# A change to a kernel

A Trainium2 kernel in Tile. Each change is traced through the code before it is run; then its result is given, and at the end why.

## The inputs

From the reference program:

~~~python
D_MODEL = 1024
BATCH = 1
SEQ = 512
DEPTH = 2
GRID_W = 64
CTX_LEN = 256
BRANCH_W = 512
NA_HEADS = 8
NA_DH = BRANCH_W // NA_HEADS
NA_WIN_R = 8
NA_WIN_C = 16
DA_HEADS = 4
DA_DH = 64
DA_VD = 2 * DA_DH
DA_QK = DA_HEADS * 2 * DA_DH
GM_GROUPS = 4
GM_CHUNK = 128
GM_GW = BRANCH_W // GM_GROUPS
N_BRANCH = 3
N_EXPERTS = 16
EC_CAPACITY = 2
EXPERT_FF = 1024
Q_BLOCK = 128
ROPE_THETA = 10000.0
ROPE_AXIS = DA_DH // 2
N_MOD = 6
EPS = 1e-6
KV_SIZES = (BRANCH_W, BRANCH_W, DA_QK, DA_HEADS * DA_VD)
Q_SIZES = (BRANCH_W, DA_QK, BRANCH_W, BRANCH_W, N_BRANCH * D_MODEL)
KV_COLS = sum(KV_SIZES)
PROJ_COLS = KV_COLS + sum(Q_SIZES)
kernel_name = "hybrid_na_diff_gmlp_ec_block"
_drawn_inputs = setup_inputs
def setup_inputs(seed: int = 0) -> dict:
    key = jax.random.key(seed)
    ks = jax.random.split(key, 32)
    f32 = jnp.float32
    def nrm(k, shape, scale):
        return jax.random.normal(k, shape, f32) * scale
    D = D_MODEL
    return {
        "x": nrm(ks[0], (BATCH, SEQ, D), 1.0),
        "c": nrm(ks[1], (BATCH, D), 1.0),
        "ctx": nrm(ks[2], (BATCH, CTX_LEN, D), 1.0),
        "c_ctx": nrm(ks[3], (D,), 1.0),
        "w_ada": nrm(ks[4], (DEPTH, D, N_MOD * D), 0.5 * D ** -0.5),
        "b_ada": nrm(ks[5], (DEPTH, N_MOD * D), 0.02),
        "g_norm1": 1.0 + nrm(ks[6], (DEPTH, D), 0.05),
        "g_norm2": 1.0 + nrm(ks[7], (DEPTH, D), 0.05),
        "w_in": nrm(ks[8], (DEPTH, D, PROJ_COLS), D ** -0.5),
        "na_rpb": nrm(ks[9], (DEPTH, NA_HEADS, 2 * NA_WIN_R - 1, 2 * NA_WIN_C - 1), 0.1),
        "da_lam_q1": nrm(ks[10], (DEPTH, DA_DH), 0.1),
        "da_lam_k1": nrm(ks[11], (DEPTH, DA_DH), 0.1),
        "da_lam_q2": nrm(ks[12], (DEPTH, DA_DH), 0.1),
        "da_lam_k2": nrm(ks[13], (DEPTH, DA_DH), 0.1),
        "da_subln_g": 1.0 + nrm(ks[14], (DEPTH, DA_VD), 0.05),
        "gm_ln_g": 1.0 + nrm(ks[15], (DEPTH, BRANCH_W), 0.05),
        "gm_ln_b": nrm(ks[16], (DEPTH, BRANCH_W), 0.02),
        "gm_w_s": nrm(ks[17], (DEPTH, GM_GROUPS, GM_CHUNK, GM_CHUNK), GM_CHUNK ** -0.5),
        "gm_b_s": 1.0 + nrm(ks[18], (DEPTH, GM_GROUPS, GM_CHUNK), 0.1),
        "w_branch": nrm(ks[19], (DEPTH, N_BRANCH, BRANCH_W, D), BRANCH_W ** -0.5),
        "w_out": nrm(ks[20], (DEPTH, D, D), D ** -0.5),
        "w_router": nrm(ks[21], (DEPTH, D, N_EXPERTS), D ** -0.5),
        "w_e1": nrm(ks[22], (DEPTH, N_EXPERTS, D, EXPERT_FF), D ** -0.5),
        "w_e3": nrm(ks[23], (DEPTH, N_EXPERTS, D, EXPERT_FF), D ** -0.5),
        "w_e2": nrm(ks[24], (DEPTH, N_EXPERTS, EXPERT_FF, D), EXPERT_FF ** -0.5),
        "g_final": 1.0 + nrm(ks[25], (D,), 0.05),
    }
def setup_inputs(seed=0):
    import zlib
    import numpy as np
    out = dict(_drawn_inputs(seed))
    spreads = {}
    factors = {'g_norm1': 2.838,
     'g_norm2': 3.796,
     'na_rpb': 8.0,
     'da_lam_q1': 6.356,
     'da_lam_k1': 8.0,
     'da_lam_q2': 25.567,
     'da_lam_k2': 3.178,
     'da_subln_g': 5.892,
     'gm_ln_g': 5.93,
     'gm_ln_b': 8.0,
     'gm_b_s': 3.165}
    for name, (base, spread) in spreads.items():
        noise = np.random.default_rng([zlib.crc32(name.encode()), seed]).standard_normal(out[name].shape)
        drawn = base * np.exp(spread * noise) if base else spread * noise
        out[name] = jnp.asarray(drawn.astype(out[name].dtype))
    for name, factor in factors.items():
        out[name] = (out[name] * factor).astype(out[name].dtype)
    return out
~~~

## The kernel

This version passes the check below. Parts that the changes do not touch are left out, as marked.

~~~python
import math
from contextlib import ExitStack
import numpy as np
import concourse.bass as bass
import concourse.tile as tile
from concourse import mybir
from concourse.masks import make_identity
F32 = mybir.dt.float32
F32R = mybir.dt.float32r
BF16 = mybir.dt.bfloat16
I32 = mybir.dt.int32
U32 = mybir.dt.uint32
AF = mybir.ActivationFunctionType
ALU = mybir.AluOpType
AX = mybir.AxisListType
PSUM = bass.MemoryType.PSUM
DRAM = bass.MemoryType.DRAM
P = 128
D = 1024
KD = D // P
NLAT = 512
NCTX = 256
DEPTH = 2
NEXP = 16
FF = 1024
CAPL = 2 * NLAT // NEXP
CAPC = 2 * NCTX // NEXP
BW = 512
EPS = 1e-6
NEG = -1e30
GRID = 64
KSTART = (0, 128, 256, None)
def fr(ap):
    return ap.bitcast(F32)
class Ctx:
    def __init__(self, **kw):
        self.__dict__.update(kw)
class Filler:
    def __init__(self, side, dense, sparse):
        self.q, self.side, self.ended, self.us = [], list(side), set(), 0.0
        self.dense, self.sparse = 1.0 / dense, 1.0 / sparse
        self.rate = self.dense
        self.left, self.pumps, self.carry = 0.0, 1, 0.0
    def push(self, name, gen, us=0.0):
        self.q.append((name, gen))
        self.left += us
    def plan(self, us, pumps):
        self.left, self.pumps, self.carry = us, pumps, 0.0
# ... lines 49 to 62 left out
    def finish(self, name):
        while name not in self.ended:
            self.step()
    def run(self, us):
        while us > 0 and self.q:
            us -= self.step()
    def pump(self):
        self.carry += max(self.left, 0.0) / max(self.pumps, 1)
        self.pumps -= 1
        self.rate = self.sparse
        while self.carry > 0 and self.q:
            self.carry -= self.step()
        self.rate = self.dense
    def done(self):
        assert not self.q
        while self.side:
            self.side.pop(0)()
def interleave(a, b):
    gens = [a, b]
    while gens:
        for g in list(gens):
            try:
                yield next(g)
            except StopIteration:
                gens.remove(g)
class Trunk:
    def __init__(self, tc, es, t):
        self.tc, self.nc, self.t = tc, tc.nc, t
        self.sb = es.enter_context(tc.tile_pool(name="sb", bufs=1))
        self.ps = es.enter_context(tc.tile_pool(name="ps", bufs=1, space=PSUM))
        self.dr = es.enter_context(tc.tile_pool(name="dr", bufs=1, space=DRAM))
        self.uid = 0
        self.early = {}
    BUFS = {"h": 12, "m": 4, "y": 4, "v": 4, "k3": 4, "q": 2, "tg": 3, "w2": 4, "e": 4, "raw": 5, "w": 6, "st": 24, "tk": 8}
    def tl(self, shape, dt, tag):
        self.uid += 1
        return self.sb.tile(shape, dt, tag=tag, bufs=self.BUFS[tag], name=f"{tag}_{self.uid}")
    def const(self, shape, dt, name):
        return self.sb.tile(shape, dt, tag=name, bufs=1, name=name)
    def p1(self, shape):
        self.uid += 1
        return self.ps.tile(shape, F32, tag="p1", bufs=4, name=f"p1_{self.uid}")
    def p2(self, shape):
        self.uid += 1
        return self.ps.tile(shape, F32, tag="p2", bufs=2, name=f"p2_{self.uid}")
    def st(self, w=1):
        return self.tl([P, w], F32, "st")
    def dram(self, shape, name):
        return self.dr.tile(shape, F32, tag=name, bufs=1, name=name)
    def load_w(self, key, tag="raw"):
        raw = self.tl([P, 1024], F32, tag)
        src = self.t[key[0]]
        for i in key[1:]:
            src = src[i]
        self.nc.sync.dma_start(raw, src)
        return raw
    def split_w(self, raw):
        nc = self.nc
        hi = self.tl([P, 1024], F32R, "w")
        nc.scalar.copy(hi, fr(raw))
        lo = self.tl([P, 1024], F32R, "w")
        nc.vector.tensor_sub(lo, fr(raw), fr(hi))
        return hi, lo
    def wchunk(self, *key):
        raw = self.early.pop(key, None)
        return self.split_w(self.load_w(key) if raw is None else raw)
    def rstd(self, ss, n):
        nc = self.nc
        v = self.st()
        nc.vector.tensor_scalar(v, ss, 1.0 / n, EPS, op0=ALU.mult, op1=ALU.add)
        r = self.st()
        nc.gpsimd.tensor_tensor(out=r, in0=v, in1=self.mhalf, op=ALU.pow)
        return r
    def row_bcast(self, cols, tag="tg"):
        nc = self.nc
        ps = self.p2([P, D])
        for k in range(KD):
            nc.tensor.transpose(ps[:, k * P:(k + 1) * P], cols[:, k:k + 1].to_broadcast([P, P]), self.ident)
        out = self.tl([P, D], F32, tag)
        nc.scalar.copy(out, ps)
        return out
    def setup(self):
        nc, t = self.nc, self.t
        self.ident = self.const([P, P], F32, "ident")
        make_identity(nc, self.ident)
        self.mhalf = self.const([P, 1], F32, "mhalf")
        nc.vector.memset(self.mhalf, -0.5)
        craw = self.st(2 * KD)
        nc.sync.dma_start(craw, t["ccT"])
        self.cs = self.const([P, KD, 2], F32, "cs")
        nc.scalar.activation(self.cs.rearrange("p k v -> p (k v)"), craw, AF.Silu)
        self.cb = [self.row_bcast(self.cs[:, :, v], "raw") for v in range(2)]
        self.bada = self.const([P, DEPTH, 48], F32, "bada")
        nc.scalar.dma_start(self.bada, t["b_ada"])
        self.gn = self.const([P, 2, DEPTH, KD], F32, "gn")
        nc.scalar.dma_start(self.gn, t["g_norm"])
        self.mod = {}
        for key, w in ((("lat", 0), 48), (("ctx", 0), 48), (("lat", 1), 48), (("ctx", 1), 16)):
            self.mod[key] = self.const([P, w], F32, f"mod{key[0]}{key[1]}")
        self.x1d = [self.dram([NLAT + NCTX, D], "x1a"), self.dram([NLAT, D], "x1b")]
        self.h2d = [self.dram([NLAT + NCTX, D], "h2a"), self.dram([NLAT, D], "h2b")]
        self.kd = {br: self.dram([4, P, 2, NCTX], f"kd{br}") for br in "ab"}
        self.vd = {br: self.dram([2, P, BW], f"vd{br}") for br in "ab"}
        self.gate = self.const([96, NEXP], F32, "gate")
        self.idx = self.const([96, NEXP], I32, "idx")
# ... lines 168 to 188 left out
    def ada_first(self):
        nc, t = self.nc, self.t
        acc = self.p2([2, D])
        xps = []
        for k in range(KD):
            self.ada_tile(0, k, "v")
            raw = self.load_w(("w_ada0", k), "m")
            for q in range(2):
                nc.tensor.matmul(acc[:, q * 512:(q + 1) * 512], lhsT=self.cs[:, k, :],
                                 rhs=fr(raw)[:, q * 512:(q + 1) * 512], start=(k == 0), stop=(k == KD - 1))
            if k == 1:
                xn = self.load_norm(t["ctx"], 0, 2, "y")
            if k == 5:
                xps = [self.xpose(xn, NCTX, d, 2) for d in range(0, KD, 2)]
        rows = self.tl([2, D], F32, "e")
        nc.scalar.copy(rows[:, :512], acc[:, :512])
        nc.vector.tensor_copy(rows[:, 512:], acc[:, 512:])
        tp = self.p2([P, 8, 2])
        for j in range(8):
            nc.tensor.transpose(tp[:, j, :], rows[:, j * P:(j + 1) * P], self.ident[:2, :2])
        for v, s in enumerate(("lat", "ctx")):
            nc.vector.tensor_copy(self.mod[s, 0][:, 8:16], tp[:, :, v])
        self.ada_bias(0, 0, 16)
        return xps
    def ada_tile(self, l, j, tag="raw"):
        nc = self.nc
        raw = self.load_w(("w_adaT", l, j), tag)
        vs = [(0, "lat")] + ([(1, "ctx")] if l == 0 or j < 16 else [])
        dump = self.tl([P, 1024], BF16, "w2")
        for v, s in vs:
            nc.vector.scalar_tensor_tensor(out=dump, in0=fr(raw), scalar=1.0, in1=self.cb[v],
                                           op0=ALU.mult, op1=ALU.mult, accum_out=self.mod[s, l][:, j:j + 1])
    def ada_bias(self, l, j0, j1):
        nc = self.nc
        for s in ("lat", "ctx"):
            e = min(j1, 16) if (s == "ctx" and l == 1) else j1
            if e > j0:
                m = self.mod[s, l][:, j0:e]
                nc.vector.tensor_add(m, m, self.bada[:, l, j0:e])
    def ab(self, s, l, which):
        nc = self.nc
        m = self.mod[s, l]
        o = 24 * which
        a = self.const([P, KD], F32, f"modA{s}{l}{which}")
        nc.vector.scalar_tensor_tensor(out=a, in0=m[:, o + 8:o + 16], scalar=1.0, in1=self.gn[:, which, l, :],
                                       op0=ALU.add, op1=ALU.mult)
        return a, m[:, o:o + 8]
    def norm_tile(self, x):
        nc = self.nc
        dump = self.tl([P, D], BF16, "w2")
        ss = self.st()
        nc.scalar.activation(dump, x, AF.Square, accum_out=ss)
        nc.vector.tensor_scalar_mul(x, x, self.rstd(ss, D))
    def pages(self, n):
        if n == NLAT:
            return [self.tl([P, 2, n], F32R, "h") for _ in range(KD)]
        pp = [self.tl([P, 2, 2, n], F32R, "h") for _ in range(KD // 2)]
        return [v[:, i] for v in pp for i in range(2)]
    def xpose(self, xn, n, d0, nd):
        ps = self.p1([P, nd, n])
        for j in range(nd):
            for i in range(n // P):
                self.nc.tensor.transpose(ps[:, j, i * P:(i + 1) * P], xn[i][:, (d0 + j) * P:(d0 + j + 1) * P], self.ident)
        return ps
    def mod_split(self, ps, a, b, d, hd, n):
        nc = self.nc
        tmp = self.tl([P, n], F32, "w2")
        nc.scalar.activation(tmp, ps, AF.Identity, scale=a[:, d:d + 1], bias=b[:, d:d + 1])
        (nc.scalar.copy if d % 2 else nc.vector.tensor_copy)(hd[:, 0, :], tmp)
        nc.vector.tensor_sub(hd[:, 1, :], tmp, fr(hd[:, 0, :]))
    def g_hT(self, xn, n, ab, h, xps=None):
        a, b = ab
        h.extend(self.pages(n))
        nd = NLAT // n
        for d0 in range(0, KD, nd):
            ps = xps[d0 // nd] if xps else self.xpose(xn, n, d0, nd)
            for j in range(nd):
                self.mod_split(ps[:, j, :], a, b, d0 + j, h[d0 + j], n)
            yield 0.5
    PAIRS = ((0, 0), (0, 1), (1, 0))
    def g_proj(self, w, h, n, ps):
        nc = self.nc
        for k in range(KD):
            for i, (a, b) in enumerate(self.PAIRS):
                nc.tensor.matmul(ps, lhsT=w[a][:, k * P:(k + 1) * P], rhs=h[k][:, b, :],
                                 start=(k == 0 and i == 0), stop=(k == KD - 1 and i == 2))
            yield 3 * n / 2400
# ... lines 276 to 288 left out
    def split_ps(self, hi, lo, ps, scale=1.0):
        nc = self.nc
        nc.scalar.activation(hi, ps, AF.Copy, scale=scale)
        nc.vector.scalar_tensor_tensor(out=lo, in0=ps, scalar=scale, in1=fr(hi), op0=ALU.mult, op1=ALU.subtract)
    def split_k(self, K, cols, src):
        nc = self.nc
        for h in range(2):
            own, other = slice(64 * h, 64 * h + 64), slice(64 - 64 * h, 128 - 64 * h)
            nc.scalar.copy(K[h][own, cols], src[own])
            nc.vector.tensor_tensor(out=K[h][other, cols], in0=src[own], in1=fr(K[h][own, cols]), op=ALU.subtract)
    def split_q(self, Q, segs, src, scale):
        nc = self.nc
        for h in range(2):
            own, other = slice(64 * h, 64 * h + 64), slice(64 - 64 * h, 128 - 64 * h)
            for d, s0, w in segs:
                x, hi = src[own, s0:s0 + w], Q[own, h, d:d + w]
                nc.scalar.activation(hi, x, AF.Copy, scale=scale)
                nc.vector.scalar_tensor_tensor(out=Q[own, 2, d:d + w], in0=x, scalar=scale, in1=fr(hi),
                                               op0=ALU.mult, op1=ALU.subtract)
            nc.scalar.dma_start(fr(Q[other, h, :]), fr(Q[own, h, :]))
    def g_values(self, c, br, c0):
        nc, t = self.nc, self.t
        l, n, hc = c.l, c.n, c.hc
        V = [self.tl([P, 2, BW], F32, "v") for _ in range(3 if c.lat else 1)]
        V = [v[:, i, :] for v in V for i in range(2)]
        c.V[br] = V
        if c.lat and hc is None:
            for i in range(2):
                nc.sync.dma_start(V[4 + i], self.vd[br][i])
        def place(vt, m, base, g):
            tp = self.p1([P, m // P, P])
            for i in range(m // P):
                nc.tensor.transpose(tp[:, i, :], vt[:, i * P:(i + 1) * P], self.ident)
            for i in range(m // P):
                nc.scalar.copy(V[base + i][:, g * P:(g + 1) * P], tp[:, i, :])
# ... lines 324 to 337 left out
        if not c.lat:
            for i in range(2):
                nc.sync.dma_start(self.vd[br][i], V[i])
    def g_keys(self, c, br, idx, w, K):
        nc = self.nc
        if not c.lat:
            for a in range(2):
                nc.sync.dma_start(self.kd[br][idx, :, a], fr(K[a][:, :NCTX]))
        elif c.hc is None:
            for a in range(2):
                nc.sync.dma_start(fr(K[a][:, NLAT:]), self.kd[br][idx, :, a])
        else:
            ps = self.p1([P, NCTX])
            yield from self.g_proj(w, c.hc, NCTX, ps)
            self.split_k(K, slice(NLAT, 768), ps)
    def g_qk(self, c, br, idx):
# ... lines 354 to 358 left out
        K = [self.tl([P, 768 if c.lat else NCTX], F32R, "k3") for _ in range(2)]
# ... lines 360 to 367 left out
        Q = self.tl([P, 3, n], F32R, "q")
# ... lines 369 to 376 left out
    def g_gates(self, c, br, j):
        nc, t = self.nc, self.t
        if j % 2 == 0:
            c.tg[br, j // 2] = self.tl([P, 2, c.n], F32, "tg")
        wg = self.wchunk("w_in", c.l, (12, 32, 48)[br] + j)
        gps = self.p1([P, c.n])
        yield from self.g_proj(wg, c.h, c.n, gps)
        nc.scalar.activation(c.tg[br, j // 2][:, j % 2, :], gps, AF.Tanh, scale=0.5)
# ... lines 385 to 417 left out
    def ytiles(self, n):
        if n == NLAT:
            return [self.tl([P, 2, n], F32R, "y") for _ in range(4)]
        yy = [self.tl([P, 2, 2, n], F32R, "y") for _ in range(2)]
        return [v[:, i] for v in yy for i in range(2)]
    def scores(self, ps, Q, h, qs, k):
        nc = self.nc
        rows = slice(64 * h, 64 * h + 64)
        nc.tensor.matmul(ps, lhsT=Q[:, h, qs], rhs=k, start=True, stop=False)
        nc.tensor.matmul(ps, lhsT=Q[rows, 2, qs], rhs=k[rows], start=False, stop=True)
# ... lines 428 to 449 left out
    def neighbourhood(self, c, F):
        nc, t = self.nc, self.t
        l, n, lat = c.l, c.n, c.lat
# ... lines 453 to 455 left out
        W = nt * P
        st = {}
        ypsd = {}
        def pre(u):
            pr, b = u
            if b == 0:
                F.finish(("kqa", pr))
        def S(u):
            pr, b = u
            K, Q = c.KQ["a", pr]
# ... lines 466 to 514 left out
        def T(u):
            pr_t, pT = st[u]
            for hh in range(2):
                tps = self.p1([P, W])
                for j in range(nt):
                    nc.tensor.transpose(tps[:, j * P:(j + 1) * P], pr_t[hh][:, j * P:(j + 1) * P], self.ident)
                nc.scalar.copy(pT[hh], tps)
        def PV(u):
# ... lines 523 to 525 left out
            V = c.V["a"]
# ... lines 527 to 535 left out
        def post(u):
            pr, b = u
            if b < nb - 1:
                return
            yps = ypsd[pr]
            if lat:
                self.split_ps(y[pr][:, 0, 64:], y[pr][:, 1, 64:], yps[:, :448])
                self.split_ps(y[pr][:, 0, :64], y[pr][:, 1, :64], yps[:, 448:])
            else:
                self.split_ps(y[pr][:, 0, :], y[pr][:, 1, :], yps)
        self.pipeline(F, [(pr, b) for pr in range(4) for b in range(nb)], pre, S, soft, T, PV, post)
        return y
    def rope(self, c, ps, scale):
        nc = self.nc
        t1 = self.tl([P, NLAT], F32, "w2")
        nc.vector.scalar_tensor_tensor(out=t1, in0=ps, scalar=scale, in1=c.rope[:, 0, :], op0=ALU.mult, op1=ALU.mult)
        t2 = self.tl([P, NLAT], F32, "w2")
        for g in range(4):
            src = slice(32 * g, 32 * g + 32)
            d = g ^ 1
            nc.vector.scalar_tensor_tensor(out=t2[32 * d:32 * d + 32, :], in0=ps[src, :], scalar=scale,
                                           in1=c.rope[src, 1, :], op0=ALU.mult, op1=ALU.mult)
        nc.vector.tensor_add(t1, t1, t2)
        return t1
    def differential(self, c, F, y):
        nc, t = self.nc, self.t
        l, n, lat = c.l, c.n, c.lat
# ... lines 563 to 566 left out
        def pre(u):
            hd, b = u
            if b == 0:
                F.finish(("kqb", hd))
        def S(u):
            hd, b = u
            K, Q = c.KQ["b", hd]
            qs = slice(b * P, (b + 1) * P)
            pss = []
            for m in range(2):
                ps = self.p2([P, nk])
                if lat:
                    self.scores(ps[:, n:], Q, m, qs, K[m][:, n:])
                self.scores(ps[:, :n], Q, m, qs, K[m][:, :n])
                pss.append(ps)
            st[u] = pss
        def soft(u):
# ... lines 584 to 597 left out
            nc.vector.scalar_tensor_tensor(out=rat, in0=sm[0], scalar=self.neglam[:, l:l + 1], in1=rc[1],
                                           op0=ALU.mult, op1=ALU.mult)
            nc.vector.scalar_tensor_tensor(out=ex[0], in0=ex[1], scalar=rat, in1=ex[0], op0=ALU.mult, op1=ALU.add)
            st[u] = [ex[0], rc[0]]
        def T(u):
            ex, rc = st[u]
            pT = self.tl([P, nk], F32, "e")
            for g in range(0, nt, 3):
                w = min(3, nt - g)
                tps = self.p1([P, w * P])
                for j in range(w):
                    nc.tensor.transpose(tps[:, j * P:(j + 1) * P], ex[:, (g + j) * P:(g + j + 1) * P], self.ident)
                nc.scalar.copy(pT[:, g * P:(g + w) * P], tps)
            st[u] = [pT, rc]
        def PV(u):
# ... lines 613 to 615 left out
            V = c.V["b"]
            ops = self.p1([P, P])
            for j in range(nt):
                nc.tensor.matmul(ops, lhsT=pT[:, j * P:(j + 1) * P], rhs=V[j][:, hd * P:(hd + 1) * P],
                                 start=(j == 0), stop=(j == nt - 1))
            on = self.tl([P, P], F32, "w2")
            ss = self.st()
            nc.scalar.activation(on, ops, AF.Square, scale=rc, accum_out=ss)
# ... lines 624 to 628 left out
        def post(u):
            hd, b = u
            qs = slice(b * P, (b + 1) * P)
            F.finish("mergeA")
            if not y:
                y.extend(self.ytiles(n))
            ot = self.p1([P, P])
            nc.tensor.transpose(ot, st[u], self.ident)
            g = self.subg[:, l:l + 1]
            nc.scalar.activation(y[hd][:, 0, qs], ot, AF.Copy, scale=g)
            nc.vector.scalar_tensor_tensor(out=y[hd][:, 1, qs], in0=ot, scalar=g, in1=fr(y[hd][:, 0, qs]),
                                           op0=ALU.mult, op1=ALU.subtract)
        self.pipeline(F, [(hd, b) for hd in range(4) for b in range(nb)], pre, S, soft, T, PV, post)
        return y
    def g_gmlp_v(self, c):
        nc, t = self.nc, self.t
        l, n, lat = c.l, c.n, c.lat
# ... lines 646 to 650 left out
        def place(vt, g):
            tp = self.p1([P, nch, P])
            for i in range(nch):
                sl = slice(i, n, 4) if lat else slice(i * P, (i + 1) * P)
                nc.tensor.transpose(tp[:, i, :], vt[:, sl], self.ident)
            for i in range(nch):
                nc.scalar.copy(vn[i][:, g * P:(g + 1) * P], tp[:, i, :])
        def norm(x):
            bs = self.st(6)
            nc.vector.bn_stats(bs, x)
            mv = self.st(2)
            nc.vector.bn_aggr(mv, bs)
            r = self.rstd(mv[:, 1:2], 1)
            nc.vector.tensor_scalar(x, x, mv[:, 0:1], r, op0=ALU.subtract, op1=ALU.mult)
            nc.vector.tensor_mul(x, x, lnr[:, 0, :])
            nc.vector.tensor_add(x, x, lnr[:, 1, :])
        prev = None
        for g in range(4):
            w = self.wchunk("w_in", l, 40 + g)
            ps = self.p1([P, n])
            yield from self.g_proj(w, c.h, n, ps)
            vt = self.tl([P, n], F32, "w2")
            nc.scalar.activation(vt, ps, AF.Gelu_apprx_tanh)
            if prev is not None:
                place(*prev)
                yield 0.1 * nch
            prev = (vt, g)
        place(*prev)
        yield 0.1 * nch
        c.vn = vn
        c.norms = [lambda x=x: norm(x) for x in vn]
    def g_gmlp_u(self, c, y):
        nc, t = self.nc, self.t
        l, n, lat = c.l, c.n, c.lat
# ... lines 685 to 692 left out
        for g in range(4):
            w = self.wchunk("w_in", l, 44 + g)
            ups = self.p1([P, n])
            yield from self.g_proj(w, c.h, n, ups)
            uu = self.tl([P, 2, n], F32, "e")
            u, mb = uu[:, 0, :], uu[:, 1, :]
            nc.scalar.activation(u, ups, AF.Gelu_apprx_tanh)
            mx = self.p1([P, nch, P])
            for ch in range(nch):
                nc.tensor.matmul(mx[:, ch, :], lhsT=c.vn[ch][:, g * P:(g + 1) * P], rhs=ws[:, g, :], start=True, stop=True)
            yield 0.2 * nch
            mbv = mb.rearrange("p (c i) -> p c i", c=nch)
            nc.vector.tensor_tensor(out=mbv, in0=mx, in1=bs[:, g, :][:, None, :].to_broadcast([P, nch, P]), op=ALU.add)
            if lat:
                uv = u.rearrange("p (i c) -> p c i", c=nch)
                nc.vector.tensor_mul(uv, uv, mbv)
            else:
                nc.vector.tensor_mul(u, u, mb)
            nc.scalar.copy(y[g][:, 0, :], u)
            nc.vector.tensor_sub(y[g][:, 1, :], u, fr(y[g][:, 0, :]))
    def g_rope(self, c):
        if c.lat:
            c.rope = self.tl([P, 2, NLAT], F32, "v")
            self.nc.sync.dma_start(c.rope, self.t["rope"])
        yield from self.g_qk(c, "b", 0)
    def mix(self, c, F, first, last=None):
        u = 24 * c.n / 2400
        uk = u + (24 * NCTX / 2400 if c.hc is not None else 0)
        c.F = F
        F.push(("kqa", 0), first)
# ... lines 723 to 735 left out
        for i in range(1, 4):
            kq = self.g_qk(c, "b", i)
            F.push(("kqb", i), interleave(kq, c.mid) if i == 3 and c.mid is not None else kq)
            for j in (0, 1) if i == 1 else (2, 3) if i == 2 else (4, 5):
                F.push(("gb", j), self.g_gates(c, 1, j))
# ... lines 741 to 748 left out
        F.push("gu", self.g_gmlp_u(c, yC))
        F.finish("gu")
        mc = self.g_merge(c, 2, yC)
        F.push("mergeC", mc if last is None else interleave(mc, last))
        F.finish("mergeC")
        F.done()
    def out_ctx(self, c):
        nc, t = self.nc, self.t
        xt = [self.tl([P, D], F32, "y") for _ in range(2)]
        for i in range(2):
            nc.sync.dma_start(xt[i], t["ctx"][i * P:(i + 1) * P, :])
        gt = self.row_bcast(self.mod["ctx", 0][:, 16:24])
        for half in range(2):
            hs = slice(half * BW, (half + 1) * BW)
            for i, ps in enumerate(self.natural(("w_outc", 0), c.mh, NCTX, half)):
                tmp = self.tl([P, BW], F32, "w2")
                nc.vector.tensor_mul(tmp, ps, gt[:, hs])
                nc.vector.tensor_add(xt[i][:, hs], xt[i][:, hs], tmp)
        for i in range(2):
            nc.sync.dma_start(self.x1d[0][NLAT + i * P:NLAT + (i + 1) * P, :], xt[i])
    def load_router(self, l):
        wr = self.tl([P, KD, NEXP], F32, "tk")
        self.nc.sync.dma_start(wr, self.t["w_router"][l])
        return wr
    def route_setup(self, s, l, rtag):
        nc = self.nc
        n = NLAT if s == "lat" else NCTX
        a, b = self.ab(s, l, 1)
        wr = self.load_router(l)
        wra = self.tl([P, KD, NEXP], F32, "tk")
        nc.vector.tensor_tensor(out=wra, in0=wr, in1=a[:, :, None].to_broadcast([P, KD, NEXP]), op=ALU.mult)
        ps = self.p1([P, NEXP])
        for d in range(KD):
            nc.tensor.matmul(ps, lhsT=b[:, d:d + 1].to_broadcast([P, P]), rhs=wr[:, d, :], start=(d == 0), stop=(d == KD - 1))
        b0 = self.tl([P, NEXP], F32, "tk")
        nc.vector.tensor_copy(b0, ps)
        return Ctx(n=n, l=l, wra=wra, b0=b0, a2=self.row_bcast(a, rtag), b2=self.row_bcast(b, rtag),
                   work=self.tl([NEXP, n], F32, "k3" if s == "lat" else "w2"), base=0 if s == "lat" else NLAT, xT={}, r={}, aff={})
    def route_T(self, R, i, x):
        nc = self.nc
        dump = self.tl([P, D], BF16, "w2")
        ss = self.st()
        nc.scalar.activation(dump, x, AF.Square, accum_out=ss)
        R.r[i] = self.rstd(ss, D)
        R.xT[i] = []
        for g in range(2):
            ps = self.p1([P, 4, P])
            for j in range(4):
                d = 4 * g + j
                nc.tensor.transpose(ps[:, j, :], x[:, d * P:(d + 1) * P], self.ident)
            o = self.tl([P, 4, P], F32, "w2")
            (nc.vector.tensor_copy if g else nc.scalar.copy)(o, ps)
            R.xT[i].append(o)
    def route_L(self, R, i):
        nc = self.nc
        xT = R.xT.pop(i)
        lg = self.p1([P, NEXP])
        for d in range(KD):
            nc.tensor.matmul(lg, lhsT=xT[d // 4][:, d % 4, :], rhs=R.wra[:, d, :], start=(d == 0), stop=(d == KD - 1))
        t = self.tl([P, NEXP], F32, "tk")
        nc.vector.scalar_tensor_tensor(out=t, in0=lg, scalar=R.r[i], in1=R.b0, op0=ALU.mult, op1=ALU.add)
        nm = self.st()
        nc.vector.tensor_reduce(out=nm, in_=t, axis=AX.X, op=ALU.max, negate=True)
        sm = self.st()
        nc.scalar.activation(t, t, AF.Exp, bias=nm, accum_out=sm)
        nc.vector.reciprocal(sm, sm)
        nc.vector.tensor_scalar_mul(t, t, sm)
        R.aff[i] = t
    def route_M(self, R, i):
        nc = self.nc
        t = R.aff.pop(i)
        ap_ = self.p1([NEXP, P])
        nc.tensor.transpose(ap_, t, self.ident)
        if R.n == NCTX:
            nc.vector.tensor_copy(R.work[:, i * P:(i + 1) * P], ap_)
            return
        src = ap_.rearrange("p (c j m) -> p m j c", j=2, m=4)
        dst = R.work.rearrange("p (m j c) -> p m j c", j=2, c=GRID)
        for j in range(2):
            if i:
                nc.vector.tensor_copy(dst[:, :, j, 16 * i - 8:16 * i + 8], src[:, :, j, :])
            else:
                nc.vector.tensor_copy(dst[:, :, j, 56:64], src[:, :, j, 0:8])
                nc.vector.tensor_copy(dst[:, :, j, 0:8], src[:, :, j, 8:16])
    def route_h2(self, R, i, x, out):
        nc = self.nc
        nc.vector.scalar_tensor_tensor(out=out, in0=x, scalar=R.r[i], in1=R.a2, op0=ALU.mult, op1=ALU.mult)
        (nc.gpsimd if R.n == NLAT else nc.vector).tensor_tensor(out=out, in0=out, in1=R.b2, op=ALU.add)
        r0 = R.base + i * P
        nc.sync.dma_start(self.h2d[R.l][r0:r0 + P, :], out)
    def g_topk(self, work, n):
        nc = self.nc
        cap = CAPL if n == NLAT else CAPC
        v = self.tl([NEXP, cap], F32, "tk")
        ix = self.tl([NEXP, cap], U32, "tk")
        for r in range(cap // 8):
            s = slice(8 * r, 8 * r + 8)
            nc.vector.max(v[:, s], work)
            nc.vector.max_index(ix[:, s], v[:, s], work)
            nc.vector.match_replace(work, v[:, s], work, -1.0)
            yield 0.0
        ixf = self.tl([NEXP, cap], F32, "tk")
        if n == NLAT:
            a = self.tl([NEXP, cap], U32, "tk")
            nc.vector.tensor_scalar(a, ix, 8, None, op0=ALU.add)
            nc.vector.tensor_scalar(a, a, 63, 3, op0=ALU.bitwise_and, op1=ALU.logical_shift_left)
            b = self.tl([NEXP, cap], U32, "tk")
            nc.vector.tensor_scalar(b, ix, 4, 4, op0=ALU.logical_shift_right, op1=ALU.bitwise_and)
            nc.vector.tensor_scalar(ix, ix, 7, None, op0=ALU.logical_shift_right)
            nc.vector.tensor_tensor(out=a, in0=a, in1=b, op=ALU.bitwise_or)
            nc.vector.tensor_tensor(out=ixf, in0=a, in1=ix, op=ALU.add)
            rows = slice(0, 64)
        else:
            nc.vector.tensor_scalar(ixf, ix, float(NLAT), None, op0=ALU.add)
            rows = slice(64, 96)
        tp = self.p1([P, 2, NEXP])
        for i, src in enumerate((ixf, v)):
            nc.tensor.transpose(tp[:cap, i, :], src, self.ident[:NEXP, :NEXP])
        nc.vector.tensor_copy(self.idx[rows, :], tp[:cap, 0, :])
        nc.vector.tensor_copy(self.gate[rows, :], tp[:cap, 1, :])
        yield 0.2
    def g_route_ctx(self, c):
        nc = self.nc
        xs = [self.tl([P, D], F32, "h") for _ in range(2)]
        for i in range(2):
            nc.sync.dma_start(xs[i], self.x1d[0][NLAT + i * P:NLAT + (i + 1) * P, :])
        R = self.route_setup("ctx", 0, "h")
        yield 3.4
        for i in range(2):
            self.route_T(R, i, xs[i])
            yield 0.9
        for i in range(2):
            self.route_L(R, i)
            yield 1.7
            self.route_h2(R, i, xs[i], xs[i])
        yield 0.0
        for i in range(2):
            self.route_M(R, i)
            yield 0.1
        tk = self.g_topk(R.work, NCTX)
        c.F.side[:0] = [lambda: next(tk, None)] * 6
    def tail_lat(self, c, src):
        nc, t = self.nc, self.t
        l, n = c.l, NLAT
        x1d = self.x1d[l]
        xt = [self.tl([P, D], F32, "y") for _ in range(4)]
        for i in range(4):
            nc.sync.dma_start(xt[i], src[i * P:(i + 1) * P, :])
        R = self.route_setup("lat", l, "q")
        gt = self.row_bcast(self.mod["lat", l][:, 16:24])
        self.gt2(l)
        banks = []
        for i in range(2):
            banks.append([self.p1([P, BW]) for _ in range(2)])
        for i in range(2):
            ps = self.p2([P, 2, BW])
            banks.append([ps[:, 0, :], ps[:, 1, :]])
        def mm(k, i, hf, w):
            for p, (a, b) in enumerate(self.PAIRS):
                nc.tensor.matmul(banks[i][hf], lhsT=c.mh[k][:, a, i * P:(i + 1) * P],
                                 rhs=w[b][:, hf * BW:(hf + 1) * BW],
                                 start=(k == 0 and p == 0), stop=(k == KD - 1 and p == 2))
        def residual(i, hf):
            hs = slice(hf * BW, (hf + 1) * BW)
            tmp = self.tl([P, BW], F32, "w2")
            nc.vector.tensor_mul(tmp, banks[i][hf], gt[:, hs])
            nc.vector.tensor_add(xt[i][:, hs], xt[i][:, hs], tmp)
# ... lines 916 to 923 left out
        def h2(i):
            self.route_h2(R, i, xt[i], self.tl([P, D], F32, "m"))
        for i in range(4):
            for hf in range(2):
                for j, w in enumerate(ws):
                    mm(KD - held + j, i, hf, w)
                residual(i, hf)
# ... lines 931 to 942 left out
        self.route_M(R, 3)
        tk = self.g_topk(R.work, n)
        next(tk)
        h2(2)
        h2(3)
        for _ in tk:
            pass
        self.moe_load(11)
    def gt2(self, l):
        nc = self.nc
        self.gtr = self.row_bcast(self.mod["lat", l][:, 40:48])
        if l == 0:
            ps = self.p2([P, D])
            for k in range(KD):
                nc.tensor.transpose(ps[:, k * P:(k + 1) * P], self.mod["ctx", l][:, 40 + k:41 + k].to_broadcast([P, P]),
                                    self.ident)
            nc.scalar.copy(self.gtr[64:96, :], ps[64:96, :])
    MTAGS = ["e"] * 4 + ["raw"] * 5 + ["h"] * 12 + ["m"] * 4 + ["y"] * 4
    MFIRST = ["v", "tg"] + MTAGS + ["tg", "q"]
    def moe_start(self, l):
        src = []
        for e in range(-1, NEXP):
            if e + 1 < NEXP:
                src += [("w_e1", l, e + 1, k) for k in range(KD)]
            if e >= 0:
                src += [("w_e2", l, e, k) for k in range(KD)]
            if e + 1 < NEXP:
                src += [("w_e3", l, e + 1, k) for k in range(KD)]
        self.msrc, self.mraw, self.mi = src, [], 0
        self.moe_load(24)
    def moe_load(self, cnt):
        for _ in range(cnt):
            if self.mi < len(self.msrc):
                i = self.mi - len(self.MFIRST)
                tag = self.MTAGS[i % len(self.MTAGS)] if i >= 0 else self.MFIRST[self.mi]
                self.mraw.append(self.load_w(self.msrc[self.mi], tag))
                self.mi += 1
    def moe_w(self, key):
        if not self.mraw:
            self.moe_load(1)
        assert self.msrc[self.mi - len(self.mraw)] == key
        w = self.split_w(self.mraw.pop(0))
        if len(self.mraw) < 28:
            self.moe_load(1)
        return w
    def experts(self, l):
        nc = self.nc
        M = 96 if l == 0 else 64
        src, dst = self.h2d[l], self.x1d[l]
        def mm_set(ps, xt, name, e, mid=None):
            for k in range(KD):
                if k == 4 and mid is not None:
                    mid()
                w = self.moe_w((name, l, e, k))
                for i, (a, b) in enumerate(self.PAIRS):
                    for hf in range(2):
                        nc.tensor.matmul(ps[:, hf * 512:(hf + 1) * 512], lhsT=xt[a][:, k, :M],
                                         rhs=w[b][:, hf * 512:(hf + 1) * 512],
                                         start=(k == 0 and i == 0), stop=(k == KD - 1 and i == 2))
        state, got = {}, {}
        def gather(e):
            if e < NEXP:
                got[e] = self.tl([M, D], F32, "v")
                nc.gpsimd.indirect_dma_start(out=got[e], out_offset=None, in_=src[:, :],
                                             in_offset=bass.IndirectOffsetOnAxis(ap=self.idx[:M, e:e + 1], axis=0))
        def rows_T(x, tag):
            if tag == "q":
# ... lines 1010 to 1013 left out
            for g in range(2):
                tp = self.p1([P, 4, M])
                for j in range(4):
                    k = 4 * g + j
                    nc.tensor.transpose(tp[:, j, :], x[:, k * P:(k + 1) * P], self.ident[:M, :M])
                s = slice(4 * g, 4 * g + 4)
                nc.scalar.copy(o[0][:, s, :M], tp)
                nc.vector.tensor_sub(o[1][:, s, :M], tp, fr(o[0][:, s, :M]))
            return o
        def stage_x(e):
            if e < NEXP:
                state["x", e] = rows_T(got.pop(e), "k3")
        def stage_h(e):
            if e >= 0:
                state["h", e] = rows_T(state.pop(("s", e)), "q")
        def stage_1(e):
            ps = self.p2([M, FF])
            mm_set(ps, state["x", e], "w_e1", e, lambda: stage_h(e - 1))
            s1 = state["s", e] = self.tl([M, FF], F32, "v")
            nc.scalar.activation(s1, ps, AF.Silu)
        def stage_3(e):
            ps = self.p2([M, FF])
            mm_set(ps, state.pop(("x", e)), "w_e3", e, lambda: stage_x(e + 1))
            s1 = state["s", e]
            nc.vector.tensor_mul(s1, s1, ps)
        def stage_2(e):
            ps = self.p2([M, D])
            mm_set(ps, state.pop(("h", e)), "w_e2", e)
            y = self.tl([M, D], F32, "tg")
            nc.vector.scalar_tensor_tensor(out=y, in0=ps, scalar=self.gate[:M, e:e + 1], in1=self.gtr[:M, :],
                                           op0=ALU.mult, op1=ALU.mult)
            nc.gpsimd.indirect_dma_start(out=dst[:, :], out_offset=bass.IndirectOffsetOnAxis(ap=self.idx[:M, e:e + 1], axis=0),
                                         in_=y, in_offset=None, compute_op=ALU.add)
        gather(0)
        gather(1)
        stage_x(0)
        stage_1(0)
        stage_3(0)
        for e in range(NEXP):
            if e + 1 < NEXP:
                stage_1(e + 1)
            else:
                stage_h(e)
            gather(e + 2)
            stage_2(e)
            if e + 1 < NEXP:
                stage_3(e + 1)
    def load_norm(self, src, r0, nt, tag):
        xs = [self.tl([P, D], F32, tag) for _ in range(nt)]
        for i, x in enumerate(xs):
            self.nc.sync.dma_start(x, src[r0 + i * P:r0 + (i + 1) * P, :])
        for x in xs:
            self.norm_tile(x)
        return xs
    def run(self):
        nc, t = self.nc, self.t
        self.setup()
        xps = self.ada_first()
        new = lambda l, s, n, hc=None, mid=None: Ctx(l=l, lat=s == "lat", n=n, nch=n // P, hc=hc, V={}, KQ={}, tg={}, h=[], mid=mid)
        c0 = new(0, "ctx", NCTX)
        for _ in self.g_hT(None, NCTX, self.ab("ctx", 0, 0), c0.h, xps):
            pass
        self.lam_setup()
        F = Filler([lambda j=j: self.ada_tile(0, j) for j in range(16, 24)], 8.0, 16.0)
        c1 = new(0, "lat", NLAT)
        def g_lat():
            xs = self.load_norm(t["x"], 0, 2, "m") + self.load_norm(t["x"][2 * P:], 0, 2, "v")
            yield 0.0
            yield from self.g_hT(xs, NLAT, self.ab("lat", 0, 0), c1.h)
        self.mix(c0, F, self.g_qk(c0, "a", 0), g_lat())
        self.ada_bias(0, 16, 24)
        self.out_ctx(c0)
        side = [lambda j=j: self.ada_tile(0, j) for j in range(24, 48)]
        side.append(lambda: self.ada_bias(0, 24, 48))
        side += [lambda j=j: self.ada_tile(1, j) for j in range(24)]
        side.append(lambda: self.ada_bias(1, 0, 24))
        F = Filler(side, 4.0, 13.0)
        c1.mid = self.g_route_ctx(c1)
        self.mix(c1, F, self.g_qk(c1, "a", 0))
        self.tail_lat(c1, t["x"])
        self.experts(0)
        for i in (4, 5, 0, 1):
            self.early["w_in", 1, i] = self.load_w(("w_in", 1, i))
        c2 = new(1, "lat", NLAT, [])
        xs = self.load_norm(self.x1d[0], 0, 4, "y")
        xc = self.load_norm(self.x1d[0], NLAT, 2, "m")
        for _ in self.g_hT(xs, NLAT, self.ab("lat", 1, 0), c2.h):
            pass
        first = interleave(self.g_hT(xc, NCTX, self.ab("ctx", 1, 0), c2.hc), self.g_qk(c2, "a", 0))
        self.cb = [self.row_bcast(self.cs[:, :, 0], "raw")]
        side = [lambda j=j: self.ada_tile(1, j) for j in range(24, 48)]
        side.append(lambda: self.ada_bias(1, 24, 48))
        self.mix(c2, Filler(side, 6.0, 16.0), first)
        self.tail_lat(c2, self.x1d[0])
        self.experts(1)
        gf = self.tl([P, D], F32, "tg")
        nc.sync.dma_start(gf, t["g_final"].partition_broadcast(P))
        for i in range(4):
            x = self.tl([P, D], F32, "y")
            nc.sync.dma_start(x, self.x1d[1][i * P:(i + 1) * P, :])
            dump = self.tl([P, D], BF16, "w2")
            ss = self.st()
            nc.scalar.activation(dump, x, AF.Square, accum_out=ss)
            nc.vector.scalar_tensor_tensor(out=x, in0=x, scalar=self.rstd(ss, D), in1=gf, op0=ALU.mult, op1=ALU.mult)
            nc.scalar.dma_start(t["out"][i * P:(i + 1) * P, :], x)
def lat_order():
    i = np.arange(NLAT)
    c = (i // 8 - 8) % GRID
    s = i % 8
    r = 2 * (s % 4) + s // 4
    return r, c
def blocks(w):
    k, n = w.shape
    return w.reshape(k // P, P, n // P, P).transpose(2, 1, 0, 3).reshape(n // P, P, k)
def rows2(w):
    k, n = w.shape
    return w.reshape(k // (2 * P), 2, P, n).transpose(0, 2, 1, 3).reshape(k // (2 * P), P, 2 * n)
def layout(inp):
    f = np.float32
    r, c = lat_order()
    perm = r * GRID + c
    a = {}
    a["x"] = inp["x"][0][perm]
# ... lines 1137 to 1169 left out
    i = np.arange(P)
    pos = (i % 2) * GRID + (i // 2 - 8) % GRID
    ws, bs = inp["gm_w_s"], inp["gm_b_s"]
    a["gm_w_lat"] = ws[:, :, pos][:, :, :, pos].transpose(0, 3, 1, 2)
# ... lines 1174 to 1176 left out
    tiles = [np.arange(128 * j, 128 * j + 128) for j in range(4)]
    kt = [(0, 1), (1, 2), (2, 3), (0, 3)]
    nr, ncol = 15, 31
    idx = np.full((P, 4, 256), nr * ncol, dtype=np.int64)
    for b in range(4):
        qi = (64 + 128 * b + np.arange(128)) % NLAT
        ki = np.concatenate([tiles[j] for j in kt[b]])
        qr, qc, kr, kc = r[qi][:, None], c[qi][:, None], r[ki][None], c[ki][None]
        cs = np.clip(qc - 8, 0, GRID - 16)
        ok = (kc >= cs) & (kc < cs + 16)
        rel = (kr - qr + 7) * ncol + (kc - qc + 15)
        idx[:, b, :] = np.where(ok, rel, nr * ncol)
    rpb = inp["na_rpb"].reshape(DEPTH, 8, nr * ncol)
    rpb = np.concatenate([rpb, np.full((DEPTH, 8, 1), NEG, f)], axis=2)
    bias = rpb[:, :, idx.reshape(P, 1024)].reshape(DEPTH, 4, 2, P, 4, 256)
    a["bias"] = bias.transpose(0, 1, 4, 3, 2, 5)
    inv = (np.float32(10000.0) ** (-(np.arange(0, 32, 2, dtype=f)) / f(32))).astype(f)
    ang = np.zeros((P, NLAT), f)
    for row in range(32):
# ... lines 1196 to 1203 left out
def kernel(**inputs):
# ... lines 1205 to 1210 left out
    for name, v in lay.items():
        v = np.ascontiguousarray(v)
        arrays[f"in_{name}"] = v
        aps[name] = nc.dram_tensor(f"in_{name}", v.shape, mybir.dt.from_np(v.dtype), kind="ExternalInput").ap()
    aps["out"] = nc.dram_tensor("out_0", (NLAT, D), F32, kind="ExternalOutput").ap()
    with tile.TileContext(nc) as tc:
        with ExitStack() as es:
            Trunk(tc, es, aps).run()
    res = run_bass_kernel_spmd(nc, [arrays], core_ids=[0])
# ... lines 1220 to 1224 left out
~~~

## The check

Each version is built for the chip and then run in the instruction-level simulator with its race detector on. The run must end, and the outputs must be finite and agree with the reference within bounds. A version can fail by a data race, a semaphore race, a deadlock, NaN or inf, wrong values, a read of memory that it has not written, or a refusal by the build. The simulator fills memory that was never written with NaN and refuses most reads of bytes that still belong to an earlier tile. Tile gives a tile its slot at its first write; tiles of one tag take their slots in the order in which the code first writes them, while other ready work may be reordered; a deadlock over slots is found when the kernel is built. The race detector takes semaphore waits and drains, with what follows from them, as order. Queue order serves between TensorE's matmuls and transposes, except in the row-tile case below; on another engine it does not order a compute instruction's write after an earlier compute instruction's read, whatever the distance. It also counts as data races, when nothing orders them, two engines on one PSUM bank and 32-partition quadrant, reads included; two matmuls from different row tiles of one tiling mode into one bank and quadrant; and two Pool instructions in which different Q7 cores both read or both write the same 16 partitions, the cores being counted from each operand's start partition. A wait on an engine's compute instruction covers its earlier compute instructions. Most reads of SBUF or PSUM bytes last written under another tensor's name are refused, padding included.

## Change 1, to the kernel above

~~~diff
--- before.py
+++ after.py
@@ -782,8 +782,11 @@
             nc.tensor.matmul(ps, lhsT=b[:, d:d + 1].to_broadcast([P, P]), rhs=wr[:, d, :], start=(d == 0), stop=(d == KD - 1))
         b0 = self.tl([P, NEXP], F32, "tk")
         nc.vector.tensor_copy(b0, ps)
+        work = self.tl([48, 256] if s == "lat" else [NEXP, n], F32, "k3" if s == "lat" else "w2")
+        if s == "lat":
+            nc.vector.memset(work, 0.0)
         return Ctx(n=n, l=l, wra=wra, b0=b0, a2=self.row_bcast(a, rtag), b2=self.row_bcast(b, rtag),
-                   work=self.tl([NEXP, n], F32, "k3" if s == "lat" else "w2"), base=0 if s == "lat" else NLAT, xT={}, r={}, aff={})
+                   work=work, base=0 if s == "lat" else NLAT, xT={}, r={}, aff={})
     def route_T(self, R, i, x):
         nc = self.nc
         dump = self.tl([P, D], BF16, "w2")
@@ -823,13 +826,17 @@
             nc.vector.tensor_copy(R.work[:, i * P:(i + 1) * P], ap_)
             return
         src = ap_.rearrange("p (c j m) -> p m j c", j=2, m=4)
-        dst = R.work.rearrange("p (m j c) -> p m j c", j=2, c=GRID)
-        for j in range(2):
-            if i:
-                nc.vector.tensor_copy(dst[:, :, j, 16 * i - 8:16 * i + 8], src[:, :, j, :])
-            else:
-                nc.vector.tensor_copy(dst[:, :, j, 56:64], src[:, :, j, 0:8])
-                nc.vector.tensor_copy(dst[:, :, j, 0:8], src[:, :, j, 8:16])
+        for h in range(2):
+            rows = slice(32 * h, 32 * h + NEXP)
+            dst = R.work[rows, :].rearrange("p (m j c) -> p m j c", j=2, c=GRID)
+            cp = (nc.vector.tensor_copy, nc.scalar.copy)[h]
+            for j in range(2):
+                x = src[:, 2 * h:2 * h + 2, j, :]
+                if i:
+                    cp(dst[:, :, j, 16 * i - 8:16 * i + 8], x)
+                else:
+                    cp(dst[:, :, j, 56:64], x[:, :, 0:8])
+                    cp(dst[:, :, j, 0:8], x[:, :, 8:16])
     def route_h2(self, R, i, x, out):
         nc = self.nc
         nc.vector.scalar_tensor_tensor(out=out, in0=x, scalar=R.r[i], in1=R.a2, op0=ALU.mult, op1=ALU.mult)
@@ -838,34 +845,52 @@
         nc.sync.dma_start(self.h2d[R.l][r0:r0 + P, :], out)
     def g_topk(self, work, n):
         nc = self.nc
-        cap = CAPL if n == NLAT else CAPC
-        v = self.tl([NEXP, cap], F32, "tk")
-        ix = self.tl([NEXP, cap], U32, "tk")
+        lat = n == NLAT
+        cap, np_ = (CAPL, 48) if lat else (CAPC, NEXP)
+        v = self.tl([np_, cap], F32, "tk")
+        ix = self.tl([np_, cap], U32, "tk")
         for r in range(cap // 8):
             s = slice(8 * r, 8 * r + 8)
             nc.vector.max(v[:, s], work)
             nc.vector.max_index(ix[:, s], v[:, s], work)
             nc.vector.match_replace(work, v[:, s], work, -1.0)
             yield 0.0
-        ixf = self.tl([NEXP, cap], F32, "tk")
-        if n == NLAT:
-            a = self.tl([NEXP, cap], U32, "tk")
-            nc.vector.tensor_scalar(a, ix, 8, None, op0=ALU.add)
-            nc.vector.tensor_scalar(a, a, 63, 3, op0=ALU.bitwise_and, op1=ALU.logical_shift_left)
-            b = self.tl([NEXP, cap], U32, "tk")
-            nc.vector.tensor_scalar(b, ix, 4, 4, op0=ALU.logical_shift_right, op1=ALU.bitwise_and)
-            nc.vector.tensor_scalar(ix, ix, 7, None, op0=ALU.logical_shift_right)
-            nc.vector.tensor_tensor(out=a, in0=a, in1=b, op=ALU.bitwise_or)
-            nc.vector.tensor_tensor(out=ixf, in0=a, in1=ix, op=ALU.add)
-            rows = slice(0, 64)
-        else:
+        ixf = self.tl([np_, cap], F32, "tk")
+        if not lat:
             nc.vector.tensor_scalar(ixf, ix, float(NLAT), None, op0=ALU.add)
-            rows = slice(64, 96)
-        tp = self.p1([P, 2, NEXP])
-        for i, src in enumerate((ixf, v)):
-            nc.tensor.transpose(tp[:cap, i, :], src, self.ident[:NEXP, :NEXP])
-        nc.vector.tensor_copy(self.idx[rows, :], tp[:cap, 0, :])
-        nc.vector.tensor_copy(self.gate[rows, :], tp[:cap, 1, :])
+            tp = self.p1([P, 2, NEXP])
+            for i, src in enumerate((ixf, v)):
+                nc.tensor.transpose(tp[:cap, i, :], src, self.ident[:NEXP, :NEXP])
+            nc.vector.tensor_copy(self.idx[64:96, :], tp[:cap, 0, :])
+            nc.vector.tensor_copy(self.gate[64:96, :], tp[:cap, 1, :])
+            yield 0.2
+            return
+        A, B = slice(0, NEXP), slice(32, 32 + NEXP)
+        vr = self.tl([np_, cap], F32, "tk")
+        nc.scalar.copy(vr[B, :], v[B, ::-1])
+        tp = self.p1([P, 4, NEXP])
+        nc.tensor.transpose(tp[:cap, 0, :], v[A, :], self.ident[A, A])
+        nc.tensor.transpose(tp[:cap, 1, :], vr[B, :], self.ident[B, B])
+        a = self.tl([np_, cap], U32, "tk")
+        nc.vector.tensor_scalar(a, ix, 8, None, op0=ALU.add)
+        nc.vector.tensor_scalar(a, a, 63, 3, op0=ALU.bitwise_and, op1=ALU.logical_shift_left)
+        b = self.tl([np_, cap], U32, "tk")
+        nc.vector.tensor_scalar(b, ix, 4, 4, op0=ALU.logical_shift_right, op1=ALU.bitwise_and)
+        nc.vector.tensor_scalar(ix, ix, 7, None, op0=ALU.logical_shift_right)
+        nc.vector.tensor_tensor(out=a, in0=a, in1=b, op=ALU.bitwise_or)
+        nc.vector.tensor_tensor(out=ixf[A, :], in0=a[A, :], in1=ix[A, :], op=ALU.add)
+        nc.vector.scalar_tensor_tensor(out=ixf[B, :], in0=a[B, ::-1], scalar=2.0, in1=ix[B, ::-1], op0=ALU.add, op1=ALU.add)
+        nc.tensor.transpose(tp[:cap, 2, :], ixf[A, :], self.ident[A, A])
+        nc.tensor.transpose(tp[:cap, 3, :], ixf[B, :], self.ident[B, B])
+        c = self.tl([cap, 4, NEXP], F32, "tk")
+        nc.scalar.copy(c[:, 0:2, :], tp[:cap, 0:2, :])
+        nc.vector.tensor_tensor(out=c[:, 2, :], in0=c[:, 0, :], in1=c[:, 1, :], op=ALU.is_ge)
+        nc.vector.tensor_tensor(out=self.gate[:cap, :], in0=c[:, 0, :], in1=c[:, 1, :], op=ALU.max)
+        nc.vector.tensor_copy(c[:, 3, :], tp[:cap, 3, :])
+        d = self.tl([cap, NEXP], F32, "tk")
+        nc.vector.tensor_sub(d, tp[:cap, 2, :], c[:, 3, :])
+        nc.vector.tensor_mul(d, d, c[:, 2, :])
+        nc.vector.tensor_add(self.idx[:cap, :], d, c[:, 3, :])
         yield 0.2
     def g_route_ctx(self, c):
         nc = self.nc
~~~

### Trace

1. The diff, hunk by hunk.
- `route_setup`: the latent `work` becomes `[48, 256]` F32 under tag "k3", zeroed by `nc.vector.memset`. The context `work` stays `[16, 256]` under "w2".
- `route_M`: the latent copies out of the PSUM tile `ap_` (tag p1, `[16, 128]`) are split by `h`. VectorE writes `work` rows 0:16 and ScalarE writes rows 32:48.
- `g_topk`, head: `v`, `ix`, `ixf` grow to 48 partitions for latent tokens (tag "tk"). The context branch returns early.
- `g_topk`, latent tail: new tiles `vr`, `c`, `d` ("tk"). One PSUM tile `tp = self.p1([P, 4, NEXP])` takes four transposes, from row ranges `A` (0:16) and `B` (32:48). A merge writes `self.gate[:64]` and `self.idx[:64]`.

2. First write of `work`. It now takes a "k3" slot at the memset in `route_setup`, at the start of `tail_lat`, instead of at the first `route_M`. The printed users of "k3" (4 slots) are the K tiles of `g_qk` and `rows_T` in `experts`. `mix` has traced every K reader before `tail_lat`, and `experts` comes after. `MTAGS` and `MFIRST` do not contain "k3". No reader of an earlier "k3" tile depends on `work`, so the earlier claim closes no cycle. The size is 1 KiB per partition against 3 KiB for a K tile.

3. Coverage in `route_M`. `src` has shape `[16, m=4, j=2, c=16]` and `dst` has `[16, m=2, j=2, c=64]`, 256 columns. For `i=0` the columns are 56:64 and 0:8, for `i=1` 8:24, for `i=2` 24:40, for `i=3` 40:56. All 64 are written for each `j` and `h`. Rows 16:32 hold the memset's zeros, so `nc.vector.max(v[:, s], work)` over 48 partitions reads written bytes only. Writes start at partitions 0 and 32.

4. Two engines on `ap_`. VectorE (`h=0`) and ScalarE (`h=1`) both read one bank, quadrant 0. The Trainium skill, page "PSUM — Partial Sum Buffer", counts a read against a read by two engines there as a collision. Is anything between them? Both reads go through the single tile `ap_`, and Tile serialises any same-bank pair of two engines within one tensor. The ScalarE copies therefore get a semaphore wait on the VectorE copies, which closes the question.

5. Top-k loop. `cap = 64`, eight rounds of eight. Each half has 256 softmax values, so 64 sorted values come out per row, none equal to the fill `-1.0`. Rows 16:32 search zeros; they yield values 0 and some indices that neither `A` nor `B` selects. `a`, `b`, `ix` are computed over all 48 rows from written data.

6. Index arithmetic. The old column was `m*128 + j*64 + c`, and the token is `8*((c+8)&63) + 4j + m`. The new column is `m'*128 + j*64 + c` with `m' = ix >> 7` in {0, 1}. `(ix >> 4) & 4` is still `4j`. For `B`, `m = m' + 2`, and `scalar=2.0` supplies it: column 200 in `B` gives `m'=1`, `j=1`, `c=8`, token `128 + 4 + 3 = 135`. In `route_M`, `i=1` places source `c=0` at column 8, source position `0*8 + 4 + 3 = 7`, token `128 + 7 = 135`. The two agree.

7. Merge. With both lists descending, `max(A[k], B[63-k])` over k is the top 64 of the union. `vr` and `ixf[B]` are both reversed with `::-1`, so value and index stay paired. `d = (idxA - idxB) * ge + idxB` is exact in fp32 below 512. `tensor_sub(d, tp[:cap, 2, :], c[:, 3, :])` has one PSUM input only. `ixf[16:32]` and `vr[0:32]` are never written and never read, since the transposes slice `A` or `B`. The order of tokens within an expert changes, which gather and scatter-add do not depend on; the halves hold distinct tokens, so indices stay unique.

8. Tag "tk", 8 slots. Context routing allocates `wr`, `wra`, `b0`, two `t`, `v`, `ix`, `ixf` as before. Latent routing writes `wr`, `wra`, `b0`, four `t`, then `v`, `ix`, `vr`, `a`, `b`, `ixf`, `c`, `d`. All readers of the first seven are traced by `self.route_M(R, 3)`, before `g_topk`. The last eight fit in eight slots even if all are live. The widest tile remains `wr` at 512 bytes, so the pool does not grow.

9. The four transposes into `tp`. The tile is 4 × 16 × 4 = 256 bytes per partition, one bank, and every output covers partitions 0:64, quadrants 0 and 1. The first is `transpose(tp[:cap, 0, :], v[A, :], self.ident[A, A])`, operands starting at partition 0. The second is `transpose(tp[:cap, 1, :], vr[B, :], self.ident[B, B])`, operands starting at partition 32. The Trainium skill, page "TensorE: Matmul & The Clock Gate", takes the row tile from the operands' start partition, so these are row tiles 0 and 32, with equal shapes (16 rows, same output size) and hence one tiling mode. Start 32 is a legal position.

10. What orders them? The second transpose waits on ScalarE's `nc.scalar.copy(vr[B, :], v[B, ::-1])`, which waits on VectorE's last write of `v`. That chain contains no completion of the first transpose. The two write disjoint columns, 0:16 and 16:32, so no data dependency joins them. Tile gives two TensorE instructions queue order only, and the check does not accept queue order across row tiles. The PSUM page of the Trainium skill states that different row tiles cannot access one bank at the same time and that software has to synchronise them. Nothing printed does.

11. The second pair repeats it. `tp[:cap, 2, :]` from `ixf[A, :]` and `tp[:cap, 3, :]` from `ixf[B, :]` wait only on the two VectorE writes of `ixf`. The first reader of `tp`, `nc.scalar.copy(c[:, 0:2, :], ...)`, is traced after all four, so no cross-engine wait separates any pair. The second and third transposes also differ in row tile.

12. Remaining places. The context branch of `g_topk` keeps both transposes at partition 0 and the rows 64:96. ScalarE and VectorE reads of `tp` fall under the serialisation of step 4. The calls of `route_M` for `i` below 3 sit in lines of `tail_lat` that are left out. The Trainium skill does not say whether a ScalarE copy takes a reversed free step or a PSUM-to-SBUF move from partition 0 to 32; the passing `split_k` shifts partitions only on VectorE, so a refusal stays possible but unshown.

13. Weighing. Values, slots and coverage hold. A build refusal of the reversed or shifted ScalarE operands would come first but rests on no printed rule. The fault of steps 9 to 11 holds on every schedule, because no wait links the row-tile-0 and row-tile-32 transposes into one bank and quadrant. The forecast is a data race reported in layer 0's latent `g_topk`, at the transpose into `tp[:cap, 1, :]`.

Verdict before the run: it fails with a data race (chance of passing: 8 in 100).

### Result

The version failed with a data race.

~~~text
PsumBankConflict: PSUM bank conflict (core 0): PE WRITE(p1_1957_9157) and the earlier PE WRITE(p1_1957_9157) both use PSUM bank 5, partitions 0-31, and nothing orders them: the earlier instruction is PE instruction #4809 and engine PE is only synchronized with PE instructions through #4808. PSUM collision: two Tensor Engine matmuls from different row tiles (stationary operands at SBUF partitions 0 and 32, tiling mode 32x128) write the same PSUM bank quadrant (partitions 0-63 and 0-63) without ordering. The PE array runs different row tiles of one tiling mode concurrently; on trn2 this is NRT error 1004 (PSUM_COLLISION) at 4 or more fp32 columns per matmul and silently wrong sums at 1-2 columns.
Prior Instruction I-9158 :  PE Matmult wait:S[DVE_49]>=1133 out=[dt.float32@p1_1957_9157_set:[[64, 64], [1, 16]]] in=[dt.float32@ident_63_set:[[128, 16], [1, 16]], dt.float32@tk_1951_9120_set:[[64, 16], [1, 64]]] start_tensor_calc=True stop_tensor_calc=True is_transpose=True tile_size=(32, 64) tile_position=(0, 0)  update:S[PE_49]++1
Current Instruction I-9159 :  PE Matmult wait:S[Activation_49]>=752 out=[dt.float32@p1_1957_9157_set+16:[[64, 64], [1, 16]]] in=[dt.float32@ident_63_set+4128:[[128, 16], [1, 16]], dt.float32@tk_1956_9155_set+2048:[[64, 16], [1, 64]]] start_tensor_calc=True stop_tensor_calc=True is_transpose=True tile_size=(32, 64) tile_position=(32, 0)  update:S[PE_49]++1
~~~

## Trying a fix

Steps 9 to 11 found it. I-9158 at tile_position (0, 0) and I-9159 at (32, 0), writing offsets 0 and +16 of p1_1957 in bank 5, are `tp`'s first two transposes; PE is synchronized only through #4808, not #4809. Each row tile needs its own bank, for both pairs.

~~~diff
--- before.py
+++ after.py
@@ -869,7 +869,8 @@
         vr = self.tl([np_, cap], F32, "tk")
         nc.scalar.copy(vr[B, :], v[B, ::-1])
-        tp = self.p1([P, 4, NEXP])
-        nc.tensor.transpose(tp[:cap, 0, :], v[A, :], self.ident[A, A])
-        nc.tensor.transpose(tp[:cap, 1, :], vr[B, :], self.ident[B, B])
+        tpa = self.p1([P, 2, NEXP])
+        tpb = self.p1([P, 2, NEXP])
+        nc.tensor.transpose(tpa[:cap, 0, :], v[A, :], self.ident[A, A])
+        nc.tensor.transpose(tpb[:cap, 0, :], vr[B, :], self.ident[B, B])
         a = self.tl([np_, cap], U32, "tk")
         nc.vector.tensor_scalar(a, ix, 8, None, op0=ALU.add)
@@ -881,13 +882,14 @@
         nc.vector.tensor_tensor(out=ixf[A, :], in0=a[A, :], in1=ix[A, :], op=ALU.add)
         nc.vector.scalar_tensor_tensor(out=ixf[B, :], in0=a[B, ::-1], scalar=2.0, in1=ix[B, ::-1], op0=ALU.add, op1=ALU.add)
-        nc.tensor.transpose(tp[:cap, 2, :], ixf[A, :], self.ident[A, A])
-        nc.tensor.transpose(tp[:cap, 3, :], ixf[B, :], self.ident[B, B])
+        nc.tensor.transpose(tpa[:cap, 1, :], ixf[A, :], self.ident[A, A])
+        nc.tensor.transpose(tpb[:cap, 1, :], ixf[B, :], self.ident[B, B])
         c = self.tl([cap, 4, NEXP], F32, "tk")
-        nc.scalar.copy(c[:, 0:2, :], tp[:cap, 0:2, :])
+        nc.scalar.copy(c[:, 0, :], tpa[:cap, 0, :])
+        nc.scalar.copy(c[:, 1, :], tpb[:cap, 0, :])
         nc.vector.tensor_tensor(out=c[:, 2, :], in0=c[:, 0, :], in1=c[:, 1, :], op=ALU.is_ge)
         nc.vector.tensor_tensor(out=self.gate[:cap, :], in0=c[:, 0, :], in1=c[:, 1, :], op=ALU.max)
-        nc.vector.tensor_copy(c[:, 3, :], tp[:cap, 3, :])
+        nc.vector.tensor_copy(c[:, 3, :], tpb[:cap, 1, :])
         d = self.tl([cap, NEXP], F32, "tk")
-        nc.vector.tensor_sub(d, tp[:cap, 2, :], c[:, 3, :])
+        nc.vector.tensor_sub(d, tpa[:cap, 1, :], c[:, 3, :])
         nc.vector.tensor_mul(d, d, c[:, 2, :])
         nc.vector.tensor_add(self.idx[:cap, :], d, c[:, 3, :])
~~~

`tpa` takes only row tile 0 and `tpb` only row tile 32, in two live tiles and so two banks; both pairs are closed. Tag p1 has four slots and two are needed together, after the last `route_M` reads its tile, so no slot deadlock is expected. PSUM does not grow. The tag tk count stays the same. What remains is a hidden fault in the merge arithmetic or the reversed operands, which the stopped run may not have reached. Chance of passing: 90 in 100.

The patched version passed the check.

The run confirms the cure of both pairs; it was not run on a chip. Each bank sees one row tile, and no order is added between `A` and `B`. It gives up one more p1 slot, and one ScalarE copy becomes two. "Each row tile needs its own bank" says too much: with the single `tp`, a wait at each change of row tile, on the completion of the transposes before it, would also serve. The printed lines show no other place to mend.

## Why change 1 failed

The rule that decides the case is in the Trainium skill, page "PSUM — Partial Sum Buffer": different row tiles of one tiling mode must not write one bank quadrant unordered, and disjoint columns do not help. Before the change both transposes into `tp` started at partition 0, where queue order suffices.

A chip would be harmed where the two overlap (not run): each writes 16 fp32 columns, and error 1004 is given from 4 columns up.

The trace in hindsight. Steps 9 and 10 decided it, and they hold. The doubt of step 12 is settled for build and simulator only: `nc.scalar.copy(vr[B, :], v[B, ::-1])` and the shifted ScalarE copies of `route_M` stand in the patched version, which passed. That pass also agrees with what steps 4 to 8 conclude. The pairs of step 11 were not reached by the failing run; the separate tiles remove them. Steps 2 and 8 rested partly on left-out lines of `mix` and `tail_lat`.

To carry over. When a change adds matmuls or transposes whose SBUF operands start at different 32-partition offsets, check whether their outputs share a PSUM bank and quadrant. TensorE queue order does not cover different row tiles of one tiling mode, so their outputs must share no bank and quadrant, or the later one must wait on the earlier one's completion.
